# A change to a kernel

A Trainium2 kernel in raw Bass. Each change is traced through the code before it is run; then its result is given, and at the end why.

## The inputs

From the reference program:

~~~python
D_MODEL = 1024
BATCH = 1
SEQ = 256
DEPTH = 2
GRID_W = 64
RMS_EPS = 1e-6
LB_FLOOR = 1e-12
MASK_VALUE = -1e30
A_DK = 128
A_DV = A_DK
A_WIDTH = D_MODEL // 2
A_HEADS = A_WIDTH // A_DK
HGRN_CHUNK = 32
B_DH = 64
B_WIDTH = D_MODEL - A_WIDTH
B_HEADS = B_WIDTH // B_DH
NA_KR = 8
NA_KC = 16
C_CONFIGS = ((128, 1), (512, 4), (2048, 16))
C_GROUPS = len(C_CONFIGS)
C_DH = 64
C_WIDTH = D_MODEL // 2
C_HPG = C_WIDTH // C_DH
ATTN_BLOCK = 128
POOL_WINDOWS = (2, 4, 8, 16)
POOL_CH = D_MODEL - C_WIDTH
POOL_GC = POOL_CH // len(POOL_WINDOWS)
D_FF = ((8 * D_MODEL // 3 + 255) // 256) * 256
FFN_CONV = 3
EVEN_IN = 5 * A_WIDTH + 3 * B_WIDTH
ODD_IN = 3 * C_GROUPS * C_WIDTH + POOL_CH
MIX_W = D_MODEL
N_EVEN = (DEPTH + 1) // 2
N_ODD = DEPTH // 2
kernel_name = 'hybrid_hgrn2_natten_dilated_pool_encoder'
F32 = jnp.float32
_drawn_inputs = setup_inputs
def setup_inputs(seed: int = 0) -> dict:
    key = jax.random.key(seed)
    ks = jax.random.split(key, 20)
    nrm = lambda k, shape, s=1.0: s * jax.random.normal(k, shape, F32)
    return {
        'x': nrm(ks[0], (BATCH, SEQ, D_MODEL)),
        'c': nrm(ks[1], (BATCH, D_MODEL)),
        'ada_w': nrm(ks[2], (DEPTH, D_MODEL, 6 * D_MODEL), 0.5 * D_MODEL ** -0.5),
        'ada_b': nrm(ks[3], (DEPTH, 6 * D_MODEL), 0.02),
        'norm_mix_g': 1.0 + nrm(ks[4], (DEPTH, D_MODEL), 0.1),
        'norm_ffn_g': 1.0 + nrm(ks[5], (DEPTH, D_MODEL), 0.1),
        'even_w_in': nrm(ks[6], (N_EVEN, D_MODEL, EVEN_IN), D_MODEL ** -0.5),
        'even_w_out': nrm(ks[7], (N_EVEN, MIX_W, D_MODEL), MIX_W ** -0.5),
        'hgrn_lb_logits': nrm(ks[8], (N_EVEN, A_WIDTH)),
        'hgrn_norm_g': 1.0 + nrm(ks[9], (N_EVEN, A_DV), 0.1),
        'na_rpb': nrm(ks[10], (N_EVEN, B_HEADS, 2 * NA_KR - 1, 2 * NA_KC - 1), 0.1),
        'odd_w_in': nrm(ks[11], (N_ODD, D_MODEL, ODD_IN), D_MODEL ** -0.5),
        'odd_w_out': nrm(ks[12], (N_ODD, MIX_W, D_MODEL), MIX_W ** -0.5),
        'pool_w': nrm(ks[13], (N_ODD, len(POOL_WINDOWS), POOL_GC, POOL_GC), POOL_GC ** -0.5),
        'pool_scale': 1.0 + nrm(ks[14], (N_ODD, POOL_CH), 0.1),
        'ffn_w_up': nrm(ks[15], (DEPTH, D_MODEL, 2 * D_FF), D_MODEL ** -0.5),
        'ffn_conv_w': nrm(ks[16], (DEPTH, FFN_CONV, D_FF), FFN_CONV ** -0.5),
        'ffn_conv_b': nrm(ks[17], (DEPTH, D_FF), 0.02),
        'ffn_w_down': nrm(ks[18], (DEPTH, D_FF, D_MODEL), D_FF ** -0.5),
        'final_norm_g': 1.0 + nrm(ks[19], (D_MODEL,), 0.1),
    }
def setup_inputs(seed=0):
    import zlib
    import numpy as np
    out = dict(_drawn_inputs(seed))
    spreads = {}
    factors = {'hgrn_norm_g': 3.635, 'na_rpb': 8.0, 'pool_scale': 3.041, 'ffn_conv_b': 8.0}
    for name, (base, spread) in spreads.items():
        noise = np.random.default_rng([zlib.crc32(name.encode()), seed]).standard_normal(out[name].shape)
        drawn = base * np.exp(spread * noise) if base else spread * noise
        out[name] = __import__('jax').numpy.asarray(drawn.astype(out[name].dtype))
    for name, factor in factors.items():
        out[name] = (out[name] * factor).astype(out[name].dtype)
    return out
~~~

## The kernel

This version passes the check below. Parts that the changes do not touch are left out, as marked.

~~~python
from contextlib import ExitStack
from functools import partial
import numpy as np
import concourse.bass as bass
from concourse import mybir
ALU = mybir.AluOpType
ACT = mybir.ActivationFunctionType
AX_X = mybir.AxisListType.X
F32 = mybir.dt.float32
F32R = mybir.dt.float32r
I32 = mybir.dt.int32
P = 128
D = 1024
T = 256
KT = D // P
TT = T // P
# ... lines 17 to 20 left out
FT = D_FF // P
GRID_W, NA_KR, NA_KC = 64, 8, 16
NA_HEADS, DH = 8, 64
# ... lines 24 to 27 left out
SCALE = DH ** -0.5
UNIT = 2048
RAW = 4
SPLIT = 2
EI, EO, UP0, DN0, OI, OO, UP1, DN1, UNITS = (0, 16, 20, 42, 53, 73, 77, 99, 110)
N_EI, N_EO, N_UP, N_DN, N_OI, N_OO = 16, 4, FT, FT // 2, 20, 4
ADA1, ADA2, ADA3, ADA4, ADAS = 8, 32, 56, 80, 88
ADA1_POOL = 20
ODD = (0, 2, 4, 6, 8, 10, 12, 14, 16, 18, 19, 1, 3, 5, 7, 9, 11, 13, 15, 17)
FIRST_HEADS, POOL_UNITS, LAST_SCORES = 9, 11, 17
BESIDE = {9: (0,), 10: (1,), 11: (2,), 12: (3,), 13: (4,), 14: (5,), 15: (6,), 16: (7,), 18: (8,), 19: (9, 10)}
BESIDE_ENDS = 11
LATE_TILES = (1, 2, 1, 2, 1, 2, 1, 2, 1, 1, 1, 1, 1, 1, 1, 1, 1, 1, 1, 1)
LAST_TILES = tuple(range(4, 20, 2))
LEVELS = (1, 2, 4, 8, 16, 32, 64, 128)
GLA_STEPS = 1 + len(LEVELS)
GLA_DONE = 2 * GLA_STEPS - 1
# ... lines 45 to 50 stand in the diff
C_PICK = C_EPS + 1
C_HMEAN = C_PICK + 63
C_NAT = C_HMEAN + P
C_LVL = C_NAT + GRID_W
C_FLIP = C_LVL + (SMALL - 1) * SB
C_DIST = C_FLIP + P
C_INV = C_DIST + TT * ROW
C_ALL = C_INV + 4 * T
V_C, V_ADAB = 0, 8
V_NMIX, V_NFFN, V_FIN, V_PSC, V_LB, V_HG, V_CB = 104, 120, 136, 144, 148, 152, 153
V_CW = 197
V_ALL = V_CW + 2 * 3 * FT
NORM_AT = (0, 11, 19, 30)
ADDED = 5
# ... lines 65 to 100 left out
def encoder(nc, x, c, ada_w, ada_b, norm_mix_g, norm_ffn_g, even_w_in, even_w_out, hgrn_lb_logits, hgrn_norm_g,
            na_rpb, odd_w_in, odd_w_out, pool_w, pool_scale, ffn_w_up, ffn_conv_w, ffn_conv_b, ffn_w_down,
            final_norm_g, consts_in, out):
    with ExitStack() as ctx:
        place = [(nc.sbuf_base + 63) // 64 * 64]
        def at(name, shape, dt, offset):
            return nc.alloc_sbuf_tensor_at(name, shape, dt, offset=offset)
        def sb(name, shape, dt=F32):
            n = 4
            for s in shape[1:]:
                n *= s
            t = at(name, shape, dt, place[0])
            place[0] += (n + 63) // 64 * 64
            return t
        def sem(name):
            return ctx.enter_context(nc.semaphore(name))
        w_raw = sb("w_raw", [P, RAW, UNIT])
        at_w = place[0]
        w_hi = sb("w_hi", [P, SPLIT, UNIT], F32R)
        w_lo = sb("w_lo", [P, SPLIT, UNIT], F32R)
        ada_raw = sb("ada_raw", [P, 2, 1024])
        mod_acc = sb("mod_acc", [P, 4096])
        xT = sb("xT", [P, KT, T])
        work = sb("work", [P, KT, T])
        consts = sb("consts", [P, C_ALL])
        vecs = sb("vecs", [P, V_ALL])
        cact = sb("cact", [P, KT])
        mods = sb("mods", [P, 2, 48])
# ... lines 129 to 137 stand in the diff
        h_hi = sb("h_hi", [P, KT, T], F32R)
        h_lo = sb("h_lo", [P, KT, T], F32R)
        arena = place[0]
        assert arena + 69 * 1024 <= nc.sbuf_usable_end, (arena, nc.sbuf_usable_end)
        K = 1024
        squared = [at(f"squared{n}", [P, KT, T], F32, arena + first * K) for n, first in enumerate((40, 60, 60, 60, 60))]
        ada_first = [at(f"ada_first{k}", [P, 2048], F32, arena + 8 * k * K)[:] for k in range(5)]
        ada_first += [ada_raw[:].rearrange("p s n -> p (s n)"), mod_acc[:, 2048:4096],
                      work[:].rearrange("p k t -> p (k t)")]
        x_tok = at("x_tok", [P, TT, D], F32, arena + 40 * K)
        rows_a = at("rows_a", [104, P], F32, arena + 48 * K)
        rows_b = at("rows_b", [93, P], F32, arena + 49 * K)
        rows_c = at("rows_c", [3 * FT, 2, P], F32, arena + 50 * K)
        RPB_RUN = 5 * (2 * NA_KC - 1) + GRID_W
        nflip = at("nflip", [P, NA_HEADS, 224], F32, arena + 56 * K)
# ... lines 153 to 160 stand in the diff
        own_k = at("own_k", [P, A_HEADS * T], F32, h_at + 4 * K)[:]
        o_sq = at("o_sq", [P, A_HEADS * T], F32, arena + 44 * K)[:]
        o_rms = at("o_rms", [P, A_HEADS * T], F32, h_at + 8 * K)[:]
        hid_hi = at("hid_hi", [P, FT, T], F32R, arena)
        hid_lo = at("hid_lo", [P, FT, T], F32R, arena + 22 * K)
        conv = at("conv", [P, 2, T], F32, arena + 44 * K)
        gated = at("gated", [P, 2, T], F32, arena + 46 * K)
        hid = at("hid", [P, 2, T], F32, arena + 48 * K)
        zo = at("zo", [P, N_OI, 512], F32, arena)
        wrap_hi = at("wrap_hi", [P, KT, 2 * 64], F32R, arena + 40 * K)
        wrap_lo = at("wrap_lo", [P, KT, 2 * 64], F32R, arena + 44 * K)
        cpt = at("cpt", [P, 2, ROW], F32, arena + 48 * K)
        ctok = at("ctok", [P, 2, P], F32, arena + 51 * K)
        PADW = T + 16
        pu = at("pu", [P, 4, PADW], F32, arena + 52 * K)
        s2 = at("s2", [P, 4, PADW], F32, arena + 52 * K + 4352)
        s4 = at("s4", [P, 3, PADW], F32, arena + 52 * K + 2 * 4352)
        s8 = at("s8", [P, 2, PADW], F32, arena + 52 * K + 2 * 4352 + 3264)
        pmean = at("pmean", [P, 4, T], F32, arena + 52 * K)
# ... lines 180 to 186 left out
        acc = ctx.enter_context(nc.psum_tensor("acc", [P, 2, 512], F32))
        big = ctx.enter_context(nc.psum_tensor("big", [P, 4, 512], F32))
        aux = ctx.enter_context(nc.psum_tensor("aux", [P, 2, 512], F32))
        diag_banks = [aux[:, 0], aux[:, 1], acc[:, 0], acc[:, 1]]
        ident = consts[:, C_ID:C_ID + P]
# ... lines 192 to 217 left out
        z_evicted, x_updated, dve_chain = sem("z_evicted"), sem("x_updated"), sem("dve_chain")
# ... lines 219 to 221 left out
        scored, shifted, exp_done, turned, probs_kept, attended, out_taken, out_turned, out_placed = (
            sem("scored"), sem("shifted"), sem("exp_done"), sem("turned"), sem("probs_kept"), sem("attended"),
            sem("out_taken"), sem("out_turned"), sem("out_placed"))
# ... lines 225 to 233 left out
        y_turned, y_copied = sem("y_turned"), [[sem(f"y_copied{t}{half}") for half in (0, 1)] for t in range(TT)]
# ... lines 235 to 256 left out
        def _(sp):
# ... lines 258 to 273 left out
            def load(i, n, src, halves_of="k"):
# ... lines 275 to 277 left out
                if halves_of == "k":
                    k = src.shape[1]
                    dst = w_raw[:, slot, :].rearrange("p (k n) -> p k n", k=k)
                    for part in (slice(0, k // 2), slice(k // 2, k)):
                        sp.dma_start(dst[:, part, :], src[:, part, :]).then_inc(w_landed[slot], 16)
                else:
                    dst = w_raw[:, slot, :].rearrange("p (k h n) -> p k h n", k=KT, h=2)
                    for h in (0, 1):
                        sp.dma_start(dst[:, :, h, :], src[:, :, h, :]).then_inc(w_landed[slot], 16)
# ... lines 287 to 339 left out
            for half in (0, 1):
                for t in range(TT):
                    cols = slice(half * 512, (half + 1) * 512)
# ... lines 343 to 346 left out
        def _(pool):
# ... lines 348 to 362 left out
            def link(ins):
                done[0] += 1
                ins.then_inc(pool_step, 1)
                pool.wait_ge(pool_step, done[0])
# ... lines 367 to 378 left out
            for h in range(A_HEADS):
                cols = slice(h * T, (h + 1) * T)
# ... lines 381 to 383 left out
            pool.tensor_tensor(qk[:, 2, :], qT, fT[0], ALU.mult).then_inc(gates_ready, 1)
            pool.wait_ge(z_evicted, N_EI)
            pool.tensor_tensor(own_k, qk[:, 0, :], qk[:, 3, :], ALU.add).then_inc(own_ready, 1)
# ... lines 387 to 390 left out
            def add_squares(idx, base):
                for k in range(1, ADDED):
# ... lines 393 to 395 left out
                    pool.tensor_tensor(squared[idx][:, 0, :], squared[idx][:, 0, :], squared[idx][:, k, :],
                                       ALU.add).then_inc(sq_summed, 1)
            add_squares(2, 0)
            pool.wait_ge(z_evicted, N_EI + POOL_UNITS)
# ... lines 400 to 423 left out
        def _(act):
            def split_hi(i, n, parts=(0, 1)):
                if isinstance(i, int) and n >= UNITS:
                    return
                if not isinstance(i, int) or n >= SPLIT:
                    act.wait_ge(w_used, i * 4 + n - SPLIT + 1)
                act.wait_ge(w_landed[n % RAW], (i + n // RAW + 1) * 32)
                for half in parts:
                    part = slice(half * UNIT // 2, (half + 1) * UNIT // 2)
                    nc.scalar.activation(w_hi[:, n % SPLIT, part], w_raw[:, n % RAW, part], ACT.Copy).then_inc(s_hi, 1)
# ... lines 434 to 440 left out
            def rms(idx):
                act.wait_ge(norm_sum, idx + 1)
                nc.scalar.activation(rstd[:], aux[:, 0, 0:T], ACT.Sqrt, bias=consts[:, C_EPS:C_EPS + 1]).then_inc(
                    rms_ready, 1)
            def norm(idx, shift):
                for k in range(KT):
                    act.wait_ge(norm_mul, idx * KT + k + 1)
                    nc.scalar.activation(h_hi[:, k, :], work[:, k, :], ACT.Identity,
                                         bias=shift[:, k:k + 1]).then_inc(h_hi_ready, 1)
# ... lines 450 to 452 left out
            nc.scalar.activation(vecs[:, 0:V_ALL], aux[:, 0, 0:V_ALL], ACT.Copy).then_inc(vecs_ready, 1)
            act.wait_ge(vecs_ready, 1)
            nc.scalar.activation(cact[:], vecs[:, V_C:V_C + KT], ACT.Silu).then_inc(cact_ready, 1)
            for b in range(4):
                act.wait_ge(x_turned, b + 1)
                nc.scalar.activation(xT[:, 2 * b:2 * b + 2, :].rearrange("p k t -> p (k t)"), big[:, b, :],
                                     ACT.Copy).then_inc(x_ready, 1)
# ... lines 460 to 465 left out
            def in_step(first, zbuf, scale):
                def step(i, n):
                    act.wait_ge(w_used, i * 4 + n + 1)
                    to = zbuf[:, bass.ds(i * 4 + (n - first), 1), :].rearrange("p u n -> p (u n)")
                    nc.scalar.activation(to, acc[:, (n - first) % 2, :], ACT.Copy, scale=scale).then_inc(z_evicted, 1)
                    if isinstance(i, int) and n + SPLIT in (EO, EO + 1):
                        return
                    split_hi(i, n + SPLIT)
                return step
            stream(act, EI, 12, 4, in_step(EI, ze, 1.0))
            act.wait_ge(lb_diff, 1)
            nc.scalar.activation(lbt[:, 1, :], lbt[:, 0, :], ACT.Exp).then_inc(lb_exp, 1)
            act.wait_ge(z_evicted, 10)
            for n in range(EI + 12, EI + N_EI):
                in_step(EI, ze, 1.0)(0, n)
                d = n - EI - 12
                if d == 0:
                    act.wait_ge(bias_kept, NA_HEADS)
                if d < 2:
                    nc.scalar.activation(qk[:, 3 * d, :], fT[d], ACT.Sigmoid, scale=-1.0).then_inc(gate_act, 1)
                    act.wait_ge(gate_act, 2 * d + 1)
# ... lines 487 to 516 stand in the diff
            nc.scalar.activation(diag[:], diag_banks[0].rearrange("p (b q) -> p b q", q=SB), ACT.Copy).then_inc(diag_taken, 1)
            act.wait_ge(out_placed, STEPS // 2)
            nc.scalar.activation(h_hi[:, 4:8, :], work[:, 4:8, :], ACT.Copy).then_inc(h_hi_ready, 1)
            act.wait_ge(gla_done, GLA_DONE - 2)
            flat = att[:].rearrange("p h t n -> p h (t n)")
            for row, col in ((0, SB), (0, 7 * SB), (SB, 0), (SB, 6 * SB)):
                nc.scalar.activation(flat[row:row + SB, :, col:col + SB], big[row:row + SB, :, col:col + SB], ACT.Copy)
            act.wait_ge(gla_done, GLA_DONE)
            nc.scalar.activation(flat[:, 0:2, P:T + P], aux[:, 0, :].rearrange("p (h n) -> p h n", h=2), ACT.Copy).then_inc(att_copied, 1)
            for b in (0, 1):
                act.wait_ge(gla_out, b + 1)
                nc.scalar.activation(work[:, 2 * b:2 * b + 2, :].rearrange("p k t -> p (k t)"), big[:, b, :],
                                     ACT.Copy).then_inc(gla_sq, 1)
                nc.scalar.activation(o_sq[:, b * 512:(b + 1) * 512], big[:, b, :], ACT.Square).then_inc(gla_sq, 1)
            for b in (0, 1):
                act.wait_ge(gla_mean, b + 1)
                nc.scalar.activation(o_rms[:, b * 512:(b + 1) * 512], aux[:, b, :], ACT.Sqrt,
                                     bias=consts[:, C_EPS:C_EPS + 1]).then_inc(gla_rms, 1)
            for b in (0, 1):
                act.wait_ge(gla_normed, b + 1)
                nc.scalar.activation(h_hi[:, 2 * b:2 * b + 2, :], work[:, 2 * b:2 * b + 2, :], ACT.Copy).then_inc(h_hi_ready, 1)
# ... lines 538 to 549 left out
            def ffn(l, first_up, first_down, idx):
                norm(idx, mods[:, l, 24:32])
                def up_step(i, n):
# ... lines 553 to 558 left out
                    nc.scalar.activation(conv[:, a, :], acc[:, a, 0:T], ACT.Identity,
                                         bias=vecs[:, bass.ds(i * 4 + (V_CB + l * FT + u), 1)],
# ... lines 561 to 567 left out
                    nc.scalar.activation(hid_hi[:, bass.ds(i * 4 + u, 1), :].rearrange("p u n -> p (u n)"),
                                         hid[:, a, :], ACT.Copy).then_inc(hid_hi_ready, 1)
# ... lines 570 to 579 left out
            def dilated(s):
                base, r = STEPS, s - 2
                if 0 <= r < STEPS:
                    act.wait_ge(turned, base + r + 1)
                    if r >= 2:
                        act.wait_ge(attended, base + r - 1)
                    nc.scalar.activation(cpt[:, r % 2, :], aux[:, r % 2, 0:ROW], ACT.Copy).then_inc(probs_kept, 1)
                if s < STEPS:
                    act.wait_ge(shifted, base + s + 1)
                    nc.scalar.activation(cs[s % 4], cs[s % 4], ACT.Exp, bias=stat[:, s % 4, 1:2],
                                         accum_out=stat[:, s % 4, 2:3]).then_inc(exp_done, 1)
                if s >= 5 and s % 2:
                    j = (s - 5) // 2
                    act.wait_ge(out_turned, base // 2 + j + 1)
                    nc.scalar.activation(by_residue(work[:, j // 2, :])[:, 2 * (j % 2):2 * (j % 2) + 2, :],
                                         big[:, 3, 0:P].rearrange("p (r b) -> p r b", r=2), ACT.Copy).then_inc(out_placed, 1)
            def odd_step(p):
                n, u, bank = OI + p, ODD[p], acc[:, p % 2, :]
                act.wait_ge(w_used, n + 1)
                if u < 14:
                    nc.scalar.activation(zo[:, u, :], bank, ACT.Copy, scale=SCALE if u < 6 else 1.0).then_inc(z_evicted, 1)
                elif u < 18:
                    for side in (0, 1):
                        lane = slice(64 * side, 64 * side + 64)
# ... lines 604 to 607 left out
                    ins.then_inc(z_evicted, 1)
                else:
                    nc.scalar.activation(zo[:, u, :].rearrange("p (g b r) -> p g r b", g=2, r=RES),
                                         bank.rearrange("p (g r b) -> p g r b", g=2, r=RES), ACT.Copy).then_inc(z_evicted, 1)
                if p < N_OI - 1:
                    split_hi(0, n + SPLIT)
            for p in range(N_OI):
# ... lines 615 to 622 left out
                if p == 3:
                    act.wait_ge(h_lo_ready, NORM_AT[2] + KT)
                    for to, frm in ((wrap_hi, h_hi), (wrap_lo, h_lo)):
                        nc.scalar.activation(to[:, :, 0:64], frm[:, :, 3 * 64:4 * 64].bitcast(F32),
                                             ACT.Copy).then_inc(wrapped, 1)
                        nc.scalar.activation(to[:, :, 64:128], frm[:, :, 0:64].bitcast(F32), ACT.Copy).then_inc(wrapped, 1)
            act.wait_ge(pool_taken, 4)
            nc.scalar.activation(h_hi[:, 4:8, :], work[:, 4:8, :], ACT.Copy).then_inc(h_hi_ready, 1)
            for s in range(BESIDE_ENDS, STEPS + 4):
# ... lines 632 to 636 left out
                if s in (12, STEPS + 3):
                    half = 0 if s == 12 else 1
                    act.wait_ge(out_placed, STEPS // 2 + 4 * (half + 1))
                    nc.scalar.activation(h_hi[:, 2 * half:2 * half + 2, :], work[:, 2 * half:2 * half + 2, :],
                                         ACT.Copy).then_inc(h_hi_ready, 1)
# ... lines 642 to 645 left out
            nc.scalar.activation(rstd[:, 0:TT], big[:, 1, 0:TT], ACT.Sqrt, bias=consts[:, C_EPS:C_EPS + 1]).then_inc(rms_ready, 1)
# ... lines 647 to 652 left out
        def _(dve):
            chained = [0]
            def link(ins):
                chained[0] += 1
                ins.then_inc(dve_chain, 1)
                dve.wait_ge(dve_chain, chained[0])
            def split_lo(i, n, parts=(0, 1)):
                if isinstance(i, int) and n >= UNITS:
                    return
                for half in parts:
                    part = slice(half * UNIT // 2, (half + 1) * UNIT // 2)
                    dve.wait_ge(s_hi, i * 8 + 2 * n + half + 1)
                    dve.tensor_tensor(w_lo[:, n % SPLIT, part], w_raw[:, n % RAW, part],
                                      w_hi[:, n % SPLIT, part].bitcast(F32), ALU.subtract).then_inc(s_lo, 1)
            def add_tile(k, q, slot, i2, t2, landed=ada_landed, before=ADA1, apart=0):
# ... lines 668 to 672 left out
                dve.scalar_tensor_tensor(out=sums, in0=ada_raw[:, slot, :], scalar=cact[:, bass.ds(k, 1)], in1=sums,
                                         op0=ALU.mult, op1=ALU.add).then_inc(ada_used, 1)
            def keep_mods(e, count, bank):
                dve.wait_ge(mod_gathered, e + 1)
                dve.tensor_copy(mod_rows[0:count, :], bank[0:count, 0:P]).then_inc(mod_kept, 1)
            def take_mods(e, l, first, count, bank):
                dve.wait_ge(mod_summed, e + 1)
                at = 48 * l + first
                cols = slice(V_ADAB + at, V_ADAB + at + count)
                dve.tensor_tensor(mods[:].rearrange("p l n -> p (l n)")[:, at:at + count], bank[:, P:P + count],
                                  vecs[:, cols], ALU.add).then_inc(mod_ready, 1)
                dve.wait_ge(mod_ready, e + 1)
            def make_gain(idx, l, first, v):
                dve.scalar_tensor_tensor(out=gain[:, idx, :], in0=mods[:, l, first:first + KT], scalar=1.0,
                                         in1=vecs[:, v:v + KT], op0=ALU.add, op1=ALU.mult).then_inc(gain_ready, 1)
            def reciprocal_rms(idx):
                dve.wait_ge(rms_ready, idx + 1)
                dve.reciprocal(rstd[:], rstd[:]).then_inc(rstd_ready, 1)
                dve.wait_ge(rstd_ready, idx + 1)
            LAG = 2
            def norm(idx, shift, order=lambda a: (a, a)):
# ... lines 694 to 696 left out
                for step in range(KT + LAG):
                    if step < KT:
                        dve.scalar_tensor_tensor(out=order(work[:, step, :])[0], in0=order(xT[:, step, :])[1],
                                                 scalar=gain[:, idx, step:step + 1], in1=order(rstd[:])[1], op0=ALU.mult,
                                                 op1=ALU.mult).then_inc(norm_mul, 1)
# ... lines 702 to 714 left out
            for k in range(KT):
                dve.wait_ge(first_landed[k], 16)
                if k == 0:
                    dve.tensor_scalar(sums, ada_first[k], cact[:, 0:1], None, ALU.mult).then_inc(ada_used, 1)
                else:
                    dve.wait_ge(ada_used, k)
                    dve.scalar_tensor_tensor(out=sums, in0=ada_first[k], scalar=cact[:, k:k + 1], in1=sums,
                                             op0=ALU.mult, op1=ALU.add).then_inc(ada_used, 1)
# ... lines 723 to 732 left out
            def add_first(tile):
                pooled = tile < ADA1_POOL
                add_tile(tile % KT, tile // KT, tile % 2, 0, (ADA1 + tile) // 2, ada_landed if pooled else rest_landed,
                         ADA1 if pooled else ADA1 + ADA1_POOL)
# ... lines 737 to 744 left out
            def keep_bias(first, last):
                for b in range(first, last):
                    dve.wait_ge(bias_turned, b + 1)
                    mask = consts[:, C_NAT:C_NAT + GRID_W].unsqueeze(1).to_broadcast([P, 6, GRID_W])
                    dve.tensor_tensor(nbias[:, b], big[:, b % 4, 0:6 * GRID_W].rearrange("p (e c) -> p e c", c=GRID_W), mask,
                                      ALU.add).then_inc(bias_kept, 1)
            stream(dve, EI, 8, 4, in_loop)
            in_step(EI + 8, (8, 9))
            in_step(EI + 9, (10, 11))
            dve.wait_ge(s_const, 16)
            keep_bias(0, 4)
            in_step(EI + 10, (12, 13))
            in_step(EI + 11, (14, 15))
            keep_bias(4, NA_HEADS)
            for n, tiles in ((12, (16, 17)), (13, (18,)), (14, (19,)), (15, ())):
                in_step(EI + n, tiles)
            dve.wait_ge(lb_exp, 1)
            link(dve.reciprocal(lbt[:, 2, :], lbt[:, 1, :]))
            link(dve.tensor_tensor(lbt[:, 3, :], lbt[:, 1, :], lbt[:, 2, :], ALU.mult))
# ... lines 764 to 808 stand in the diff
                dve.wait_ge(diag_taken, s)
                col = C_LVL + (s - 1) * SB
                mask = consts[:, col:col + SB].bitcast(I32).unsqueeze(1).to_broadcast([P, A_HEADS * TT, SB])
                dve.copy_predicated(diag[:], mask, src).then_inc(diag_taken, 1)
            dve.wait_ge(own_ready, 1)
            for n in range(len(LEVELS) - 1):
                if n < len(LEVELS) - 2:
                    pairs = tot[n].rearrange("p (b two) -> p b two", two=2)
                    link(dve.tensor_tensor(tot[n + 1], pairs[:, :, 0], pairs[:, :, 1], ALU.mult))
                for c in (0, 1):
                    dve.wait_ge(gla_done, 2 * (n + 1) + c)
                    grow(dve, 2, 1, n, c)
                    grow(dve, 0, 0, n, c).then_inc(gla_grown, 1)
                if n:
                    take_diag(n)
            dve.wait_ge(diag_taken, SMALL)
            for q in range(P // SB):
                rows = slice(SB * q, SB * (q + 1))
# ... lines 827 to 830 left out
            dve.tensor_copy(att[:, 2:4].rearrange("p h t n -> p h (t n)")[:, :, P:T + P],
                            aux[:, 1, :].rearrange("p (h n) -> p h n", h=2)).then_inc(att_ready, 1)
# ... lines 833 to 836 left out
            def head_pair(b):
# ... lines 838 to 846 left out
                dve.tensor_tensor(o, o, gT[:, part], ALU.mult).then_inc(gla_normed, 1)
# ... lines 848 to 850 left out
            def out_projection(l, first):
                sq = squared[1 + 2 * l]
                for n in range(first, first + N_EO):
                    last = n == first + N_EO - 1
                    if n >= first + 2:
# ... lines 856 to 859 left out
                        dve.tensor_tensor(sq[:, 0:2, :], sq[:, 0:2, :], sq[:, k:k + 2, :], ALU.add).then_inc(sq_added, 1)
                    for g in (0, 1):
                        k, bank = 2 * (n - first) + g, (n - first + (g if last else 0)) % 2
# ... lines 863 to 866 left out
                        dve.scalar_tensor_tensor(out=xT[:, k, :], in0=acc[:, bank, g * T:(g + 1) * T],
                                                 scalar=mods[:, l, 16 + k:17 + k], in1=xT[:, k, :], op0=ALU.mult,
                                                 op1=ALU.add).then_inc(x_updated, 1)
# ... lines 870 to 886 left out
            def ffn(l, first_up, first_down, idx):
# ... lines 888 to 891 left out
                def up_step(adding):
                    def step(i, n):
# ... lines 894 to 898 left out
                        dve.scalar_tensor_tensor(out=conv[:, a, 1:T], in0=acc[:, a, 0:T - 1], scalar=tap(0),
                                                 in1=conv[:, a, 1:T], op0=ALU.mult, op1=ALU.add).then_inc(conv_taps, 1)
                        dve.wait_ge(conv_taps, nu * 2 + 1)
                        dve.scalar_tensor_tensor(out=conv[:, a, 0:T - 1], in0=acc[:, a, 1:T], scalar=tap(2),
                                                 in1=conv[:, a, 0:T - 1], op0=ALU.mult, op1=ALU.add).then_inc(conv_taps, 1)
                        split_lo(i, n + SPLIT, (0,))
                        dve.wait_ge(silu_ready, nu + 1)
                        dve.tensor_tensor(hid[:, a, :], gated[:, a, :], acc[:, a, T:2 * T], ALU.mult).then_inc(hid_ready, 1)
# ... lines 907 to 938 left out
                for k in range(KT):
# ... lines 940 to 944 left out
                    dve.scalar_tensor_tensor(out=xT[:, k, :], in0=summed,
                                             scalar=mods[:, l, 40 + k:41 + k], in1=xT[:, k, :], op0=ALU.mult,
                                             op1=ALU.add).then_inc(x_updated, 1)
# ... lines 948 to 994 left out
            dve.reciprocal(rstd[:, 0:TT], rstd[:, 0:TT]).then_inc(rstd_ready, 1)
            dve.wait_ge(rstd_ready, 5)
            for half, bank in ((0, acc[:, 1, :]), (1, big[:, 0, :])):
                dve.wait_ge(y_turned, half + 1)
                dve.tensor_scalar(y_tok[:, 1, half * 512:(half + 1) * 512], bank, rstd[:, 1:2], None,
                                  ALU.mult).then_inc(y_copied[1][half], 1)
        @block.tensor
        def _(pe):
# ... lines 1003 to 1010 left out
            def feature_major(n, a, h_from=None, order=range(KT), per=1, beside=()):
                steps = [(k, g) for k in order for g in (0, 1)] if h_from is not None else \
                    [(k, g) for g in (0, 1) for k in range(KT)]
                for count, (k, g) in enumerate(steps):
                    if h_from is not None and count % (2 * per) == 0:
                        pe.wait_ge(h_lo_ready, h_from + count // (2 * per) + 1)
                    cols = slice(k * 256 + g * P, k * 256 + (g + 1) * P)
# ... lines 1018 to 1023 left out
            def token_major(n, a, order=None, beside=()):
                for t in range(TT):
                    for k in range(KT):
                        cols = slice(k * 256, (k + 1) * 256)
# ... lines 1028 to 1047 left out
            def norm_sum_of(idx, first=0, last=KT):
                for k in range(first, last):
                    pe.wait_ge(norm_sq, KT * idx + k + 1)
                    ins = pe.matmul(aux[:, 0, 0:T], mean_w, squared[idx][:, k, :], start=(k == 0), stop=(k == KT - 1),
                                    skip_group_check=True)
                if last == KT:
                    ins.then_inc(norm_sum, 1)
            def norm_sum_down(idx, base):
                rest = list(range(ADDED, KT))
                for n, k in enumerate(rest[:-1] + [0] + rest[-1:]):
# ... lines 1058 to 1061 left out
                    ins = pe.matmul(aux[:, 0, 0:T], mean_w, squared[idx][:, k, :], start=(n == 0), stop=(n == len(rest)),
                                    skip_group_check=True)
                ins.then_inc(norm_sum, 1)
            def norm_sum_of_sums(idx, l):
                pe.wait_ge(sq_added, 2 * l + 2)
                for n, k in enumerate((0, 1, KT - 2, KT - 1)):
                    pe.wait_ge(norm_sq, KT * idx + k + 1)
                    ins = pe.matmul(aux[:, 0, 0:T], mean_w, squared[idx][:, k, :], start=(n == 0), stop=(n == 3),
                                    skip_group_check=True)
                ins.then_inc(norm_sum, 1)
            def last_of(n, a):
                for g in (0, 1):
                    if g:
                        pe.wait_ge(x_updated, (KT if n < OO else 3 * KT) - 2)
                    for k in range(KT):
                        cols = slice(k * 256 + g * P, k * 256 + (g + 1) * P)
# ... lines 1078 to 1092 left out
            def mod_turn(e, count, bank):
                pe.wait_ge(mod_kept, e + 1)
                pe.transpose(bank[:, P:P + count], mod_rows[0:count, :], ident[0:count, 0:count]).then_inc(mod_summed, 1)
# ... lines 1096 to 1111 left out
            mod_sum(0, ADA1, 16, aux[:, 1])
            mod_turn(0, 16, aux[:, 1])
            units(EI, EI, 6, feature_major, z_evicted, 0, h_from=NORM_AT[0])
            units(EI, EI + 6, 2, token_major, z_evicted, 0)
            def turn_bias(first, last):
                for b in range(first, last):
                    if b >= 4:
                        pe.wait_ge(bias_kept, b - 3)
                    run = nflip[:, b, :]
                    windows = bass.AP(run.tensor, run.offset, [run.ap[0], [2 * NA_KC - 1, 6], [1, GRID_W]])
                    pe.matmul(big[:, b % 4, 0:6 * GRID_W], consts[:, C_FLIP:C_FLIP + P], windows, start=True,
                              stop=True).then_inc(bias_turned, 1)
            units(EI, EI + 8, 2, feature_major, z_evicted, 0)
            pe.wait_ge(s_const, 16)
            pe.wait_ge(s_bias, 16 * 2)
            turn_bias(0, 4)
            units(EI, EI + 10, 2, feature_major, z_evicted, 0)
# ... lines 1129 to 1177 stand in the diff
            pe.wait_ge(gates_ready, 1)
            for s in range(GLA_STEPS):
                h = LEVELS[s - 1]
                for c in (0, 1):
                    if s >= 2:
# ... lines 1183 to 1190 stand in the diff
                        if s < SMALL:
                            for b in range(T // SB):
                                tok = hd * T + b * SB
                                row, col = (b % 2) * SB, (hd * TT + b // 2) * SB
                                to = diag_banks[s % 4][row:row + SB, col:col + SB]
                                if s == 0:
                                    ins = pe.matmul(to, own_k[:, tok:tok + SB], qT[:, tok:tok + SB], start=True, stop=True,
                                                    skip_group_check=True)
                                    continue
                                for side, k, q in ((1, 0, 2), (0, 3, 1)):
                                    ins = pe.matmul(side_of(to, h, side), qk[:, k, tok:tok + SB],
                                                    side_of(qk[:, q, tok:tok + SB], h, side), start=True, stop=True,
                                                    skip_group_check=True)
                            continue
                        for b in range(T // (2 * h)):
                            for d in (0, 1):
# ... lines 1207 to 1212 left out
                                ins = pe.matmul(to, flat[:, k0:k0 + h], flat[:, q0:q0 + h], start=True, stop=True,
                                                skip_group_check=True)
# ... lines 1215 to 1233 left out
            def head_mean(b):
                pe.wait_ge(gla_sq, 2 * b + 2)
                pe.matmul(aux[:, b, :], hmean_w, o_sq[:, b * 512:(b + 1) * 512], start=True, stop=True).then_inc(
                    gla_mean, 1)
            def part_of(n, u, ks, ready, first=False, last=False):
                split_ready(0, 2, n)
                pe.wait_ge(h_lo_ready, ready)
                for count, k in enumerate(ks):
                    for g in (0, 1):
                        cols = slice(k * 256 + g * P, k * 256 + (g + 1) * P)
# ... lines 1244 to 1259 left out
            def ffn(l, first_up, first_down, idx):
                norm_sum_of_sums(idx, l)
                units(first_up, first_up, N_UP, feature_major, hid_ready, l * FT, h_from=NORM_AT[idx])
                def down_unit(i, n):
# ... lines 1264 to 1269 left out
                    for kk, g in order:
                        hk = bass.ds(i * 4 + (2 * u + kk), 1)
                        hh = [a[:, hk, :].rearrange("p u n -> p (u n)") for a in (hid_hi, hid_lo)]
                        cols = slice(kk * D + g * P, kk * D + (g + 1) * P)
# ... lines 1274 to 1320 left out
            def dilated(s):
                base = STEPS
                if s < STEPS and s % 2 == 0:
                    if s == 8:
                        pe.wait_ge(z_evicted, N_EI + LAST_SCORES)
                        pe.wait_ge(pool_taken, 4)
                    if s >= 2:
                        pe.wait_ge(shifted, base + s)
# ... lines 1329 to 1376 left out
            def half_of(u, ks, ready, first):
                n = OO + u
                split_ready(0, 2, n)
                for count, k in enumerate(ks):
                    if k % 2 == 0:
                        pe.wait_ge(h_lo_ready, ready[k // 2])
                    for g in (0, 1):
                        cols = slice(k * 256 + g * P, k * 256 + (g + 1) * P)
# ... lines 1385 to 1450 left out
~~~

## The check

Each version is built for the chip and then run in the instruction-level simulator with its race detector on. The run must end, and the outputs must be finite and agree with the reference within bounds. A version can fail by a data race, a semaphore race, a deadlock, NaN or inf, wrong values, a read of memory that it has not written, or a refusal by the build. The simulator fills memory that was never written with NaN and refuses most reads of bytes that still belong to an earlier tile.

## Change 1, to the kernel above

~~~diff
--- before.py
+++ after.py
@@ -45,6 +45,7 @@
 SB = 64
 SMALL = 1 + LEVELS.index(SB)
 STEPS = 16
+PAIRS = STEPS // 2
 RES = 4
 ROW = T + 2 * T // RES
 C_ID, C_MEAN, C_EPS = 0, 128, 256
@@ -129,9 +130,11 @@
         gain = sb("gain", [P, 4, KT])
         rstd = sb("rstd", [P, T])
         lbt = sb("lbt", [P, 6, A_HEADS])
+        ntok = sb("ntok", [P, 2, P])
         mod_rows = sb("mod_rows", [32, P])
         table_sink = sb("table_sink", [P, 1])
         stat = sb("stat", [P, 4, 4])
+        pstat = sb("pstat", [P, 2, 3, 2])
         poolw = sb("poolw", [P, 4, P])
         place[0] += (64 - (place[0] - at_w)) % 128
         h_at = place[0]
@@ -153,8 +156,7 @@
         ze = at("ze", [P, N_EI, 512], F32, arena)
         nbias = at("nbias", [P, NA_HEADS, 6, GRID_W], F32, arena + 32 * K)
         ns = at("ns", [P, 4, T], F32, arena + 44 * K)
-        npt = at("npt", [P, 2, TT * P], F32, arena + 48 * K)
-        ntok = at("ntok", [P, 2, P], F32, arena + 50 * K)
+        npt = at("npt", [P, 2, 2, T], F32, arena + 48 * K)
         diag = at("diag", [P, A_HEADS * TT, SB], F32, arena + 20 * K)
         att = at("att", [P, A_HEADS, TT, T], F32, arena + 32 * K)
         qk = at("qk", [P, 4, A_HEADS * T], F32, arena + 52 * K)
@@ -487,30 +489,31 @@
                     nc.scalar.activation(fT[d], fT[d], ACT.Sigmoid).then_inc(gate_act, 1)
                 elif d == 2:
                     nc.scalar.activation(qT, qT, ACT.Silu).then_inc(gate_act, 1)
-            def attend(base, scores, kept, tokens, placed, beside=lambda s: None):
-                width = scores.shape[2]
-                for s in range(STEPS + 7):
-                    if s < STEPS:
-                        act.wait_ge(shifted, base + s + 1)
-                        nc.scalar.activation(scores[:, s % 4, :], scores[:, s % 4, :], ACT.Exp,
-                                             bias=stat[:, s % 4, 1:2], accum_out=stat[:, s % 4, 2:3]).then_inc(exp_done, 1)
-                    if 0 <= s - 2 < STEPS:
-                        r = s - 2
-                        act.wait_ge(turned, base + r + 1)
-                        if r >= 2:
-                            act.wait_ge(attended, base + r - 1)
-                        nc.scalar.activation(kept[:, r % 2, :], aux[:, r % 2, 0:width], ACT.Copy).then_inc(probs_kept, 1)
-                    if s >= 7 and (s - 6) % 2:
-                        j = (s - 6) // 2
-                        act.wait_ge(out_turned, base // 2 + j + 1)
-                        nc.scalar.activation(placed(j), tokens(big[:, 3, 0:P]), ACT.Copy).then_inc(out_placed, 1)
-                    beside(s)
-            def beside_heads(s):
-                if s in (8, 10):
-                    split_hi(0, EO, ((s - 8) // 2,))
-                if s in (12, 14):
-                    split_hi(0, EO + 1, ((s - 12) // 2,))
-            attend(0, ns, npt, lambda a: a, lambda j: work[:, 4 + j // 2, (j % 2) * P:(j % 2 + 1) * P], beside_heads)
+            def attend_even(p):
+                if p < PAIRS:
+                    act.wait_ge(shifted, 2 * p + 2)
+                    for b in (0, 1):
+                        nc.scalar.activation(ns[:, 2 * (p % 2) + b, :], ns[:, 2 * (p % 2) + b, :], ACT.Exp,
+                                             bias=pstat[:, p % 2, 0, b:b + 1], accum_out=pstat[:, p % 2, 1, b:b + 1]).then_inc(
+                            exp_done, 1)
+                if p in (4, 5):
+                    split_hi(0, EO, (p - 4,))
+                if p in (6, 7):
+                    split_hi(0, EO + 1, (p - 6,))
+                r = p - 1
+                if 0 <= r < PAIRS:
+                    act.wait_ge(turned, 2 * r + 2)
+                    if r >= 2:
+                        act.wait_ge(attended, 2 * r - 2)
+                    nc.scalar.activation(npt[:, r % 2].rearrange("p b k -> p (b k)"), aux[:, r % 2, :], ACT.Copy).then_inc(
+                        probs_kept, 2)
+                r = p - 3
+                if r >= 0:
+                    act.wait_ge(out_turned, r + 1)
+                    nc.scalar.activation(work[:, 4 + r // 2, (r % 2) * P:(r % 2 + 1) * P], acc[:, r % 2, P:2 * P],
+                                         ACT.Copy).then_inc(out_placed, 1)
+            for p in range(PAIRS + 3):
+                attend_even(p)
             nc.scalar.activation(gT, gT, ACT.Silu).then_inc(gate_act, 1)
             preload(ACT.Sqrt)
             act.wait_ge(gla_done, 1)
@@ -764,45 +767,48 @@
             link(dve.tensor_tensor(lbt[:, 0, :], lbt[:, 3, :], lbt[:, 3, :], ALU.subtract))
             dve.tensor_scalar(lbt[:, 4, :], lbt[:, 0, :], LB_FLOOR, None, ALU.max)
             dve.tensor_scalar(lbt[:, 5, :], lbt[:, 0, :], -1.0, 1.0, ALU.mult, ALU.add).then_inc(lb_ready, 1)
-            def attend(base, scores, tok, shift, beside=lambda s: None):
-                for s in range(STEPS + 4):
-                    if s >= 4:
-                        r = s - 4
-                        j = r // 2
-                        dve.wait_ge(exp_done, base + r + 1)
-                        link(dve.reciprocal(stat[:, r % 4, 3:4], stat[:, r % 4, 2:3]))
-                        dve.wait_ge(attended, base + r + 1)
-                        if r % 2 == 0 and j >= 2:
-                            dve.wait_ge(out_turned, base // 2 + j - 1)
-                        dve.tensor_scalar(tok[:, j % 2, (r % 2) * DH:(r % 2 + 1) * DH], acc[:, r % 2, 0:DH],
-                                          stat[:, r % 4, 3:4], None, ALU.mult).then_inc(out_taken, 1)
-                    if s < STEPS:
-                        dve.wait_ge(scored, base + s + 1)
-                        if s >= 4:
-                            dve.wait_ge(turned, base + s - 3)
-                        link(shift(s, 2 * (s // 4) + s % 2, s // 2 % 2))
-                        link(dve.tensor_reduce(stat[:, s % 4, 0:1], scores[:, s % 4, :], AX_X, ALU.max))
-                        dve.tensor_scalar(stat[:, s % 4, 1:2], stat[:, s % 4, 0:1], -1.0, None,
-                                          ALU.mult).then_inc(shifted, 1)
-                    beside(s)
-            def nat_shift(s, h, t):
-                e = 2 - 2 * t
-                return dve.scalar_tensor_tensor(out=ns[:, s % 4, :], in0=big[:, s % 3, 0:T], scalar=SCALE,
-                                                op0=ALU.mult, op1=ALU.add,
-                                                in1=nbias[:, h, e:e + 4, :].rearrange("p e c -> p (e c)"))
+            def mark(ins):
+                chained[0] += 1
+                ins.then_inc(dve_chain, 1)
+            def attend_even(p):
+                if p < PAIRS:
+                    a, h, e = p % 2, 2 * (p // 2), 2 - 2 * (p % 2)
+                    dve.wait_ge(scored, 2 * p + 2)
+                    if p >= 2:
+                        dve.wait_ge(turned, 2 * p - 2)
+                    for b in (0, 1):
+                        ins = dve.scalar_tensor_tensor(out=ns[:, 2 * a + b, :], in0=big[:, 2 * a + b, 0:T], scalar=SCALE,
+                                                       op0=ALU.mult, op1=ALU.add,
+                                                       in1=nbias[:, h + b, e:e + 4, :].rearrange("p e c -> p (e c)"))
+                        if b == 0:
+                            mark(ins)
+                    link(ins)
+                    dve.tensor_reduce(pstat[:, a, 0, :], ns[:, 2 * a:2 * a + 2, :], AX_X, ALU.max, negate=True).then_inc(
+                        shifted, 2)
+                r = p - 2
+                if 0 <= r < PAIRS:
+                    dve.wait_ge(exp_done, 2 * r + 2)
+                    link(dve.reciprocal(pstat[:, r % 2, 2, :], pstat[:, r % 2, 1, :]))
+                    dve.wait_ge(attended, 2 * r + 2)
+                    if r >= 2:
+                        dve.wait_ge(out_turned, r - 1)
+                    for b in (0, 1):
+                        ins = dve.tensor_scalar(ntok[:, r % 2, b * DH:(b + 1) * DH], acc[:, r % 2, b * DH:(b + 1) * DH],
+                                                pstat[:, r % 2, 2, b:b + 1], None, ALU.mult)
+                    ins.then_inc(out_taken, 2)
             def dil_shift(s):
                 h, t = 2 * (s // 4) + s % 2, s // 2 % 2
                 col = C_DIST + t * ROW
                 return dve.scalar_tensor_tensor(out=cs[s % 4], in0=consts[:, col:col + ROW], scalar=-slope(0, h),
                                                 in1=big[:, s % 2, 0:ROW], op0=ALU.mult, op1=ALU.add)
-            def beside_heads(s):
-                if s in (1, 3, 5, 7):
-                    add_first(ADA1_POOL + s // 2)
-                if s in (10, 12):
-                    split_lo(0, EO, ((s - 10) // 2,))
-                if s in (14, 16):
-                    split_lo(0, EO + 1, ((s - 14) // 2,))
-            attend(0, ns, ntok, nat_shift, beside_heads)
+            for p in range(PAIRS + 2):
+                attend_even(p)
+                if p < 4:
+                    add_first(ADA1_POOL + p)
+                if p in (5, 6):
+                    split_lo(0, EO, (p - 5,))
+                if p in (7, 8):
+                    split_lo(0, EO + 1, (p - 7,))
             def take_diag(s):
                 dve.wait_ge(gla_done, 2 * s + 1)
                 src = diag_banks[s % 4].rearrange("p (b q) -> p b q", q=SB)
@@ -1129,49 +1135,48 @@
             turn_bias(4, NA_HEADS)
             units(EI, EI + 12, 2, feature_major, z_evicted, 0)
             units(EI, EI + 14, 2, token_major, z_evicted, 0)
-            def attend(base, width, scores_of, values_of, kept, tok, values_at, beside=lambda s: None):
-                for s in range(STEPS + 6):
-                    if s < STEPS:
-                        if s >= 3:
-                            pe.wait_ge(shifted, base + s - 2)
-                        scores_of(big[:, s % 3, :], 2 * (s // 4) + s % 2, s // 2 % 2).then_inc(scored, 1)
-                    beside(s)
-                    if 0 <= s - 2 < STEPS:
-                        r = s - 2
-                        pe.wait_ge(exp_done, base + r + 1)
-                        if r >= 2:
-                            pe.wait_ge(probs_kept, base + r - 1)
-                        for j in range(width // P):
-                            ins = pe.transpose(aux[:, r % 2, j * P:(j + 1) * P],
-                                               ns[:, r % 4, j * P:(j + 1) * P], ident)
-                        ins.then_inc(turned, 1)
-                    if 0 <= s - 3 < STEPS:
-                        r = s - 3
-                        if r == 0:
-                            pe.wait_ge(z_evicted, values_at)
-                        pe.wait_ge(probs_kept, base + r + 1)
-                        if r >= 2:
-                            pe.wait_ge(out_taken, base + r - 1)
-                        values_of(acc[:, r % 2, 0:DH], kept[:, r % 2, :], 2 * (r // 4) + r % 2,
-                                  r // 2 % 2).then_inc(attended, 1)
-                    if s >= 6 and s % 2 == 0:
-                        j = (s - 6) // 2
-                        pe.wait_ge(out_taken, base + 2 * j + 2)
-                        if j >= 1:
-                            pe.wait_ge(out_placed, base // 2 + j)
-                        pe.transpose(big[:, 3, 0:P], tok[:, j % 2, :], ident).then_inc(out_turned, 1)
-            def nat_scores(bank, h, t):
-                lane = slice((h % 2) * DH, (h % 2 + 1) * DH)
-                cols = (h // 2 % 2) * T
-                q = ze[lane, 10 + h // 4, cols + t * P:cols + (t + 1) * P]
-                return pe.matmul(bank[:, 0:T], q, ze[lane, 12 + h // 4, cols:cols + T], start=True, stop=True)
-            def nat_values(dst, probs, h, t):
-                for kt in range(TT):
-                    v = ze[:, 14 + h // 4, kt * T + (h % 4) * DH:kt * T + (h % 4 + 1) * DH]
-                    ins = pe.matmul(dst, probs[:, kt * P:(kt + 1) * P], v, start=(kt == 0), stop=(kt == TT - 1))
-                return ins
+            def attend_even(p):
+                if p < PAIRS:
+                    a, h, t = p % 2, 2 * (p // 2), p % 2
+                    if p >= 2:
+                        pe.wait_ge(shifted, 2 * p - 2)
+                    cols = (h // 2 % 2) * T
+                    for b in (0, 1):
+                        lane = slice(b * DH, (b + 1) * DH)
+                        ins = pe.matmul(big[:, 2 * a + b, 0:T], ze[lane, 10 + h // 4, cols + t * P:cols + (t + 1) * P],
+                                        ze[lane, 12 + h // 4, cols:cols + T], start=True, stop=True)
+                    ins.then_inc(scored, 2)
+                r = p - 1
+                if 0 <= r < PAIRS:
+                    pe.wait_ge(exp_done, 2 * r + 2)
+                    if r >= 2:
+                        pe.wait_ge(probs_kept, 2 * r - 2)
+                    for b in (0, 1):
+                        for kt in range(TT):
+                            ins = pe.transpose(aux[:, r % 2, b * T + kt * P:b * T + (kt + 1) * P],
+                                               ns[:, 2 * (r % 2) + b, kt * P:(kt + 1) * P], ident)
+                    ins.then_inc(turned, 2)
+                r = p - 2
+                if 0 <= r < PAIRS:
+                    if r == 0:
+                        pe.wait_ge(z_evicted, N_EI)
+                    pe.wait_ge(probs_kept, 2 * r + 2)
+                    if r >= 2:
+                        pe.wait_ge(out_placed, r - 1)
+                    h = 2 * (r // 2)
+                    for b in (0, 1):
+                        for kt in range(TT):
+                            v = ze[:, 14 + h // 4, kt * T + (h % 4 + b) * DH:kt * T + (h % 4 + b + 1) * DH]
+                            ins = pe.matmul(acc[:, r % 2, b * DH:(b + 1) * DH], npt[:, r % 2, b, kt * P:(kt + 1) * P], v,
+                                            start=b == 0 and kt == 0, stop=(kt == TT - 1), skip_group_check=True)
+                    ins.then_inc(attended, 2)
+                r = p - 3
+                if r >= 0:
+                    pe.wait_ge(out_taken, 2 * r + 2)
+                    pe.transpose(acc[:, r % 2, P:2 * P], ntok[:, r % 2, :], ident).then_inc(out_turned, 1)
             pe.wait_ge(z_evicted, 14)
-            attend(0, T, nat_scores, nat_values, npt, ntok, N_EI)
+            for p in range(PAIRS + 3):
+                attend_even(p)
             S = A_HEADS * T
             flat = qk[:].rearrange("p a n -> p (a n)")
             pe.wait_ge(own_ready, 1)
@@ -1183,8 +1188,8 @@
                         pe.wait_ge(gla_grown, 2 * (s - 2) + c + 1)
                     if s >= 4 and s < SMALL and c == 0:
                         pe.wait_ge(diag_taken, s - 3)
-                    if s == SMALL and c == 0:
-                        pe.wait_ge(out_placed, STEPS // 2)
+                    if s == 2 and c == 0:
+                        pe.wait_ge(out_placed, PAIRS)
                     if s == SMALL + 1 and c == 0:
                         pe.wait_ge(diag_taken, SMALL - 1)
                     for hd in (2 * c, 2 * c + 1):
~~~

### Trace

1. Inventory, in diff order.
 - `PAIRS = 8`.
 - `ntok` (1024 B) and `pstat` `[P, 2, 3, 2]` (48 B, padded to 64) become `sb` tensors ahead of the arena.
 - `npt` becomes `[P, 2, 2, T]`, 4096 B at arena+48K.
 - ScalarE `attend_even`: exp on `ns` with `pstat` fields 0 and 1, copy `aux` to `npt`, copy `acc[:, r%2, P:2P]` to `work`; the `split_hi` calls move.
 - VectorE: `mark`, a pairwise shift, `tensor_reduce(..., negate=True)`, a pairwise reciprocal, and `tensor_scalar` into `ntok`; the `split_lo` and `add_first` calls move.
 - TensorE: scores into `big[2a+b]`, transposes into a whole `aux` bank, values into `acc` columns 0:128, output transpose into `acc` columns 128:256.
 - GLA: the `out_placed` wait moves from `s == SMALL` to `s == 2`.

2. Is there room? D_FF = 2816, FT = 22, C_ALL = 2816, V_ALL = 329. In bytes: w_raw 32768, w_hi and w_lo 32768, ada_raw 8192, mod_acc 16384, xT and work 16384, consts 11264, vecs 1344, cact 64, mods 384, gain 128, rstd 1024, lbt 128, ntok 1024, mod_rows 512, table_sink 64, stat 64, pstat 64, poolw 2048. Total 124608. Distance from `at_w` is 91840, which is 64 mod 128, so the pad is 0. With h_hi and h_lo the arena starts at 140992, and 69K more gives 211648. The Trainium skill's SBUF page gives about 208 KiB usable, 212992. The margin is 1344 B before any nonzero base; the base is not printed. The old total was 210624. No refusal is shown.

3. Does `npt` now hit a neighbour? It covers 48K to 52K; `ns` ends at 48K and `qk` starts at 52K. The `rows_*` tensors at 48K to 51K belong to the input load, which the old `npt` and `ntok` overlaid too. The added 51K to 52K has no printed user in this phase. Closed on the printed lines.

4. Semaphore totals. `scored`, `shifted`, `turned`, `probs_kept`, `attended` and `out_taken` rise 2 × 8 = 16; `exp_done` rises 1 × 16; `out_turned` and `out_placed` rise 8. `dilated` uses bases 16 and 8, so the totals fit.

5. `big` banks. Pair p uses banks 2(p%2) and 2(p%2)+1. For p = 2 the wait is `shifted >= 2`, pair 0; for p = 7, 12, pair 5. First use: `z_evicted >= 14` follows ScalarE's `bias_kept >= 8` wait, so the bias reads are over. The two heads use row lanes 0:64 and 64:128 but different banks, so there is no row-tile collision.

6. `aux` and `npt`. Transposes of pair r wait for `probs_kept >= 2r-2`, pair r-2. The ScalarE copy waits for `attended >= 2r-2`, again pair r-2. For r = 7 both are 12. Closed.

7. `acc` accumulation flags. The first matmul (b = 0, kt = 0) starts and clears the bank's bits. For b = 1, kt = 0 without start, columns 64:128 have clear bits, so it overwrites, and kt = 1 adds. The PSUM page states this overwrite rule. The transpose into columns 128:256 of that bank comes after `out_taken >= 2r+2`, when both sums have been read.

8. `acc` ownership. Values of pair r wait for `out_placed >= r-1`, so pair r-2 has been copied by ScalarE, and before that taken by VectorE. For r = 2 this is 1, for r = 7 it is 6. Pair 0 waits for all 16 evictions. The VectorE pair increments only on its second `tensor_scalar`; that queue is strict FIFO. Closed.

9. GLA handover. s = 0 and s = 1 use `aux`; TensorE has already waited for `probs_kept >= 16`. s = 2 uses `acc[:, 0]` after `out_placed >= 8`, and `big` is used only later. No cycle: ScalarE reaches 8 placements without GLA.

10. `ns` and `pstat` field 0. VectorE writes pair p after `turned >= 2p-2`. That means pair p-2 was transposed, hence its exps finished and field 0 is free. `mark` and `link` wait for both shifts before the reduce. Its operands have shapes [P, 2, 256] and [P, 2].

11. `pstat` field 1, two slots. ScalarE writes it through `accum_out=pstat[:, p % 2, 1, b:b + 1]`. VectorE reads it in `link(dve.reciprocal(pstat[:, r % 2, 2, :], pstat[:, r % 2, 1, :]))` with r = p-2, the same slot as p. Is the read of pair p-2 ordered before the write of pair p?
 - VectorE, p = 2: shifts, then `tensor_reduce` raises `shifted` to 6, and only afterwards comes the r = 0 block: `exp_done >= 2`, reciprocal reading `pstat[:, 0, 1, :]`.
 - ScalarE, p = 2: `wait_ge(shifted, 6)`, then exp writing `pstat[:, 0, 1, 0:1]`. The release precedes the reciprocal in VectorE's program.

12. Could another wait order it? Before exp of p = 2, ScalarE waited for `turned >= 2` (r = 0), which depends only on exp of pair 0; no `out_turned` wait has occurred. At p = 5 the latest is `out_turned >= 2`, from iteration 4, covering pair 1, while the reciprocal in question is pair 3. At p = 7 it is `out_turned >= 4`, pair 3, against pair 5. The `attended` waits concern TensorE, which does not wait for that reciprocal. The removed code ran the reciprocal of r = s-4 before the shift that released exp s, so it was ordered. Here nothing orders the pair for p = 2 to 7.

13. `ntok` slot r%2 is rewritten after `out_turned >= r-1`, pair r-2. Both hold.

14. Weighing: the field 1 conflict between ScalarE's accumulator write and VectorE's reciprocal read is missing an edge on every schedule, first at pair 2. Typical timing may let the reciprocal win and leave values right, but the race detector should report it. The tight space total and increments of 2 are lesser risks. The forecast is a data race on `pstat`.

Verdict before the run: it fails with a data race (chance of passing: 6 in 100).

### Result

The version failed with a data race.

~~~text
RaceCondition: Single-core race (core 0)
WRITE(pstat_67) without proper synchronization with prior op READ(pstat_67) which is DVE instruction #106, but this WRITE is only synchronized with DVE instructions through #105.
Prior Instruction I-2344 : DVE Reciprocal wait:S[exp_done]>=2 out=[dt.float32@pstat_67_set+4:[[12, 128], [1, 2]]] in=[dt.float32@pstat_67_set+2:[[12, 128], [1, 2]]]  update:S[dve_chain]++1
Current Instruction I-1094 : ACT Activation wait:S[shifted]>=6 out=[dt.float32@ns_88_set:[[1024, 128], [1, 256]], dt.float32@pstat_67_set+2:[[12, 128], [1, 1]]] in=[dt.float32@ns_88_set:[[1024, 128], [1, 256]], dt.float32@pstat_67_set:[[12, 128], [1, 1]], 1, 0] func=ActivationFunctionType.Exp  update:S[exp_done]++1
~~~

## Trying a fix

Steps 11 and 12 found this. VectorE #106 is the pair 0 reciprocal reading pstat_67 at offset 2; ScalarE I-1094, the pair 2 Exp, waits for shifted>=6, covering VectorE only through #105, the reduce. The reciprocal must precede that reduce, which adds no SBUF.

~~~diff
--- before.py
+++ after.py
@@ -772,4 +772,8 @@
                 ins.then_inc(dve_chain, 1)
             def attend_even(p):
+                r = p - 2
+                if 0 <= r < PAIRS:
+                    dve.wait_ge(exp_done, 2 * r + 2)
+                    link(dve.reciprocal(pstat[:, r % 2, 2, :], pstat[:, r % 2, 1, :]))
                 if p < PAIRS:
                     a, h, e = p % 2, 2 * (p // 2), 2 - 2 * (p % 2)
@@ -786,8 +790,5 @@
                     dve.tensor_reduce(pstat[:, a, 0, :], ns[:, 2 * a:2 * a + 2, :], AX_X, ALU.max, negate=True).then_inc(
                         shifted, 2)
-                r = p - 2
                 if 0 <= r < PAIRS:
-                    dve.wait_ge(exp_done, 2 * r + 2)
-                    link(dve.reciprocal(pstat[:, r % 2, 2, :], pstat[:, r % 2, 1, :]))
                     dve.wait_ge(attended, 2 * r + 2)
                     if r >= 2:
~~~

For p = 2 to 7 the reciprocal of pair p-2 now completes through its link before the reduce releases Exp p, so the slot is free. Pairs 6 and 7 still get theirs at p = 8 and 9. The earlier exp_done wait adds no cycle, since the turned wait already needed those exps. Totals and space are unchanged. The remaining risk is a second fault in the acc reuse, the moved GLA wait or left-out lines. Chance of passing: 85 in 100.

The patched version passed the check.

The pass confirms that ordering the reciprocal before the reduce clears the race and that no second fault shows in the simulator; the patched version was not run on a chip. The patch cures the fault. It gives up running pair p-2's reciprocal after the release of Exp p. "must precede that reduce" is too strong: a third `pstat` slot would also put each reciprocal before the release of its slot's next writer.

## Why change 1 failed

The deciding rule, that where the reader and the next writer are on two different compute engines some wait of the next writer must be met only after the last read of the slot to be overwritten, comes from the code and the message. Before the change, program order kept it: the reciprocal for s-4 ran before the shift that released exp s. The Trainium skill's overview says engines run independently and unsynchronized access is a real hazard. On a chip a late reciprocal could use pair 2's sum for pair 0.

The trace in hindsight. Steps 11 and 12 decided it, with the right buffer, field, slot, wait value and first pair, and they hold. The patched version keeps the layout of steps 2 and 3 and the slots and banks of steps 5 to 10, so the bank sharing, the shared start flag and the moved `out_placed` wait raised no complaint in the simulator; that does not settle them for a chip. Step 9's "`big` is used only later" rested partly on left-out GLA lines, and step 2 on an unprinted base. The trace named no second fault.

To carry over. When a software pipeline is regrouped and its slots cut, compare, for each statistic in a slot, the increment that releases the next writer with the last read of that slot in the releasing engine's program order. Where the read comes later, or is on another engine, look for a chain of waits that orders it before the write, as step 12 did. Check each field apart, since here fields 0 and 2 were ordered and field 1 was not.
